# A change to a kernel

A Trainium2 kernel in Tile. Each change is traced through the code before it is run; then its result is given, and at the end why.

## The inputs

From the reference program:

~~~python
D_MODEL = 1024
BATCH = 1
SEQ = 1024
DEPTH = 2
N_MIXERS = 2
NORM_EPS = 1e-5
DILATED_GROUPS = ((128, 1), (512, 4), (2048, 16))
N_GROUPS = len(DILATED_GROUPS)
ATTN_HEADS = 8
HEAD_DIM = D_MODEL // ATTN_HEADS
ATTN_WIDTH = ATTN_HEADS * HEAD_DIM
ATTN_IN = N_GROUPS * 3 * ATTN_WIDTH
ATTN_BLOCK = 128
ROPE_THETA = 10000.0
GLA_HEADS = 4
GLA_KEY_DIM = D_MODEL // 2
GLA_VAL_DIM = D_MODEL
GLA_DK = GLA_KEY_DIM // GLA_HEADS
GLA_DV = GLA_VAL_DIM // GLA_HEADS
GLA_GATE_RANK = 16
GLA_GATE_NORMALIZER = 16.0
GLA_CHUNK = 64
GLA_IN = 2 * GLA_KEY_DIM + 2 * GLA_VAL_DIM + GLA_GATE_RANK
D_FF = 4 * D_MODEL
kernel_name = "hybrid_dilated_attn_gla_sqrelu"
_drawn_inputs = setup_inputs
def setup_inputs(seed: int = 0) -> dict:
    key = jax.random.key(seed)
    ks = jax.random.split(key, 16)
    n_attn = (DEPTH + 1) // N_MIXERS
    n_gla = DEPTH // N_MIXERS
    def w(k, shape, fan_in):
        return jax.random.normal(k, shape, jnp.float32) * (fan_in ** -0.5)
    def gain(k, shape):
        return 1.0 + 0.02 * jax.random.normal(k, shape, jnp.float32)
    return {
        "x": jax.random.normal(ks[0], (BATCH, SEQ, D_MODEL), jnp.float32),
        "norm_mix_w": gain(ks[1], (DEPTH, D_MODEL)),
        "norm_mlp_w": gain(ks[2], (DEPTH, D_MODEL)),
        "final_norm_w": gain(ks[3], (D_MODEL,)),
        "attn_w_in": w(ks[4], (n_attn, D_MODEL, ATTN_IN), D_MODEL),
        "attn_w_out": w(ks[5], (n_attn, ATTN_WIDTH, D_MODEL), ATTN_WIDTH),
        "gla_w_in": w(ks[6], (n_gla, D_MODEL, GLA_IN), D_MODEL),
        "gla_w_gate_up": w(ks[7], (n_gla, GLA_GATE_RANK, GLA_KEY_DIM), GLA_GATE_RANK),
        "gla_b_gate": 0.02 * jax.random.normal(ks[8], (n_gla, GLA_KEY_DIM), jnp.float32),
        "gla_norm_w": gain(ks[9], (n_gla, GLA_DV)),
        "gla_w_out": w(ks[10], (n_gla, GLA_VAL_DIM, D_MODEL), GLA_VAL_DIM),
        "mlp_w_up": w(ks[11], (DEPTH, D_MODEL, D_FF), D_MODEL),
        "mlp_w_down": w(ks[12], (DEPTH, D_FF, D_MODEL), D_FF),
    }
def setup_inputs(seed=0):
    import zlib
    import numpy as np
    out = dict(_drawn_inputs(seed))
    spreads = {}
    factors = {'norm_mix_w': 2.924,
     'final_norm_w': 9.054,
     'gla_b_gate': 8.0,
     'gla_norm_w': 20.291,
     'norm_mlp_w': 2.728}
    for name, (base, spread) in spreads.items():
        noise = np.random.default_rng([zlib.crc32(name.encode()), seed]).standard_normal(out[name].shape)
        drawn = base * np.exp(spread * noise) if base else spread * noise
        out[name] = __import__('jax').numpy.asarray(drawn.astype(out[name].dtype))
    for name, factor in factors.items():
        out[name] = (out[name] * factor).astype(out[name].dtype)
    return out
~~~

## The kernel

This version passes the check below. Parts that the changes do not touch are left out, as marked.

~~~python
import math
from collections import deque
from contextlib import ExitStack
import concourse.bass as bass
import concourse.tile as tile
from concourse import mybir
from concourse._compat import with_exitstack
F32 = mybir.dt.float32
F32R = mybir.dt.float32r
BF16 = mybir.dt.bfloat16
U32 = mybir.dt.uint32
AF = mybir.ActivationFunctionType
# ... lines 13 to 16 left out
P = 128
# ... lines 18 to 21 left out
HEADS = 8
HD = 128
AW = HEADS * HD
NG = 3
# ... lines 26 to 36 left out
def hybrid_trunk(ctx, tc, x, norm_mix, norm_mlp, norm_fin, a_in, a_out, g_in, g_up, g_b, g_nw,
                 g_out, m_up, m_down, tab, msk, gmask, ident_d, out):
    nc = tc.nc
    pe, act, dve, pool, sp = nc.tensor, nc.scalar, nc.vector, nc.gpsimd, nc.sync
    cst = ctx.enter_context(tc.tile_pool(name="cst", bufs=1))
    wk = ctx.enter_context(tc.tile_pool(name="wk", bufs=1))
# ... lines 43 to 46 left out
        return wk.tile(shape, dt, name=name, tag="h8", bufs=12)
    def k4(shape, dt, name):
        return wk.tile(shape, dt, name=name, tag="k4", bufs=25)
    def t2(shape, dt, name):
        return wk.tile(shape, dt, name=name, tag="t2", bufs=8)
    def r6(shape, name):
        return wk.tile(shape, F32, name=name, tag="r6", bufs=1)
    def sm(shape, name):
        return wk.tile(shape, F32, name=name, tag="sm", bufs=19)
# ... lines 56 to 70 left out
    def tick():
        now[0] += 1
        run_due()
        for _ in range(rate[0]):
# ... lines 75 to 88 left out
    class Weights:
# ... lines 90 to 109 left out
        def prep(self, eng=pool):
# ... lines 111 to 126 left out
            act.activation(hi, src, AF.Copy)
# ... lines 128 to 154 left out
    def load_norm_w(row):
        t = k4([P, D], F32, "wbc")
        sp.dma_start(t, bass.AP(tensor=row.tensor, offset=row.offset, ap=[[0, P], [1, D]]))
# ... lines 158 to 162 left out
    def split(hi, lo, src, on_act=True):
        if on_act:
            act.activation(hi, src, AF.Copy)
# ... lines 166 to 170 left out
    def rstd_of(ss, n, scale):
        v, y, t = (sm([P, n], name) for name in "vyt")
        act.activation(t, ss, AF.Ln, scale=scale, bias=eps)
        dve.tensor_scalar(v, ss, scale, EPS, op0=OP.mult, op1=OP.add)
        act.activation(y, t, AF.Exp, scale=-0.5)
# ... lines 176 to 183 left out
    def row_rstd(rows):
        n = len(rows)
        ss = sm([P, n], "ss")
        for i, r in enumerate(rows):
            junk = t2([P, D], BF16, "junk")
            act.activation(junk, r, AF.Square, accum_out=ss[:, i:i + 1])
        return rstd_of(ss, n, 1.0 / D)
    def norm_scale(rows, wbc, step=512, y=None):
        y = row_rstd(rows) if y is None else y
        xn = [k4([P, D], F32, "xn") for _ in rows]
# ... lines 194 to 207 left out
    def turn_eight(srcs):
        ps = [bank("pT") for _ in range(2)]
# ... lines 210 to 218 left out
        def at(tiles, k):
            n = 4 // len(tiles)
            return tiles[k // n][:, k % n, :]
# ... lines 222 to 228 left out
    class Halves:
        def __init__(self, xs, wbc, up, spill):
# ... lines 231 to 234 left out
            self.two = lambda name, dt: [k4([P, 2, 512], dt, name) for _ in range(2)]
# ... lines 236 to 242 left out
        def turn(self, p, pairs=(0, 2, 1, 3)):
            if p % 2 == 0 and (p // 2, 0) not in self.a:
                for k in range(2):
                    self.a[p // 2, k] = self.one("a", F32)
            xn = self.xn[p]
            if self.wbc is not None:
                for c in range(2):
                    dst = self.a[p // 2, c][0][:, :, 256 * (p % 2):256 * (p % 2) + 256]
                    dst = dst.rearrange("p k (i e t) -> p k i e t", e=2, t=64)
                    cols = [512 * c + 128 * k for k in range(4)]
                    for e, ps in enumerate(turn_eight([xn[i][:, n:n + 128] for n in cols for i in range(2)])):
                        act.activation(dst[:, :, :, e, :], ps.rearrange("p (k i t) -> p k i t", k=4, i=2), AF.Copy)
                return
            for kp in pairs:
                ps = bank("pT").rearrange("p (k t) -> p k t", k=2)
                for k in range(2):
                    for i in range(2):
                        c = 256 * kp + 128 * k
                        pe.transpose(ps[:, k, 128 * i:128 * i + 128], xn[i][:, c:c + 128], ident)
                dst = self.a[p // 2, kp // 2][0][:, 2 * (kp % 2):2 * (kp % 2) + 2, 256 * (p % 2):256 * (p % 2) + 256]
                for k in range(2):
                    act.activation(dst[:, k, :], ps[:, k, :], AF.Copy, scale=self.wcol[:, 2 * kp + k:2 * kp + k + 1])
# ... lines 265 to 276 left out
        def first_high(self, c, kp):
            ps, s = self.ps[c, kp], self.up.h[("a11", "a12")[c]]
            for k in range(2):
                n = 2 * kp + k
                act.activation(s.hi[0][:, n, :256], ps[:, k, :], AF.Copy, scale=self.wcol[:, 4 * c + n:4 * c + n + 1])
# ... lines 282 to 287 left out
        def first_keep(self, c, kp):
            ps, a = self.ps.pop((c, kp)), self.a[0, c]
            for k in range(2):
                n = 2 * kp + k
                act.activation(a[0][:, n, :256], ps[:, k, :], AF.Copy, scale=self.wcol[:, 4 * c + n:4 * c + n + 1])
        def split(self, name, src, c, hi, lo):
# ... lines 294 to 297 left out
            for x, t in pieces(c, src, s.hi):
                act.activation(t, x, AF.Copy)
            for x, t, r in pieces(c, src, s.hi, s.lo):
                dve.tensor_tensor(r, x, t.bitcast(F32), op=OP.subtract)
        def combine(self, c, to, x, y, op):
            for t, u, v in pieces(c, to, x, y):
                dve.tensor_tensor(t, u, v, op=op)
        def cut(self, name, c):
            a = self.a
            src = {"a11": a.get((0, 0)), "a12": a.get((0, 1)), "a22": a.get((1, 1)),
                   "s1": getattr(self, "s1", None), "s2": getattr(self, "s2", None),
                   "s3": a.get((1, 0)), "s4": a.get((0, 1))}[name]
# ... lines 310 to 324 left out
        def middle(self, tb):
            if tb == 3:
                self.turn(0)
# ... lines 328 to 330 left out
            elif tb == 5:
                self.turn(1)
# ... lines 333 to 335 left out
            elif tb == 7:
                self.turn(2)
# ... lines 338 to 351 left out
        def finish(self):
# ... lines 353 to 363 left out
            self.turn(3)
# ... lines 365 to 421 left out
        def finish_keys(self, low_rank):
# ... lines 423 to 432 left out
            self.turn(2)
# ... lines 434 to 442 left out
            self.turn(3)
# ... lines 444 to 507 left out
    class Ahead:
        def __init__(self, take, raw, out):
# ... lines 510 to 512 left out
            for p in range(AHEAD):
                self.plan(p)
        def plan(self, p):
# ... lines 516 to 530 left out
            def cut(hi, lo, src, *stored):
                act.activation(hi, src, AF.Copy)
# ... lines 533 to 561 left out
        def step(self):
            late = list(self.behind)
            self.behind.clear()
            for fn in late:
# ... lines 566 to 568 left out
    class Trickle:
        def __init__(self, out):
# ... lines 571 to 573 left out
            for p in range(GH):
                self.plan(p)
# ... lines 576 to 581 left out
        def rows(self, k):
            if k < 0:
                return
            raw, scale = self.raw.pop(k), gnw[:, k % 2:k % 2 + 1]
            both = [k4([P, D], F32R, n) for n in ("whi", "wlo")]
            act.activation(both[0], raw, AF.Copy, scale=scale)
            def rest():
                dve.scalar_tensor_tensor(both[1], raw, scale, both[0].bitcast(F32), op0=OP.mult, op1=OP.subtract)
                for t, to in zip(both, wout[k]):
                    sp.dma_start(to, t.bitcast(F32))
            self.behind.append(rest)
        def plan(self, p):
            r = {}
            def load():
                t = wk.tile([P, 3, 4, DK], F32, name="traw", tag="r6", bufs=1)
                x = t2([P, 4, DK], F32, "traw1")
                r.update(b11=t[:, 0], b12=t[:, 1], b22=t[:, 2], b21=x)
                for n, (k, b) in (("b11", (0, 0)), ("b21", (1, 0)), ("b22", (1, 1)), ("b12", (0, 1))):
                    sp.dma_start(r[n], cols(g_in, 512 * b + DK * p, DK, 4 * k, 4))
            def cut(src, hi, lo, i, j):
                both = k4([P, 2, 4, DK], F32R, "tb")
                h, l = both[:, 0], both[:, 1]
                act.activation(h, r[src], AF.Copy)
                def rest():
                    dve.tensor_tensor(l, r[src], h.bitcast(F32), op=OP.subtract)
                    for t, n, k in ((h, hi, i), (l, lo, j)):
                        sp.dma_start(self.out[p][PARTS.index(n)][:, 512 * k:512 * k + 512]
                                     .rearrange("p (a b) -> p a b", a=4), t.bitcast(F32))
                self.behind.append(rest)
            def less(a, b, c):
                dve.tensor_tensor(r[a], r[b], r[c], op=OP.subtract)
            def d():
                cut("b22", "d", "d", 0, 1)
                less("b11", "b12", "b11")
            def three():
                cut("b11", "bh", "bl", 1, 1)
                less("b12", "b22", "b12")
                less("b22", "b22", "b11")
            def four():
                cut("b22", "bh", "bl", 0, 0)
                less("b21", "b21", "b22")
            self.todo.extend((lambda: (load(), self.rows(2 * p - 2)), lambda: self.rows(2 * p - 1),
                              lambda: cut("b11", "ah", "al", 0, 0),
                              lambda: cut("b21", "ah", "al", 1, 1),
                              d, three,
                              lambda: (four(), self.load_rows(2 * p)),
                              lambda: cut("b12", "gh", "gl", 0, 0),
                              lambda: (cut("b21", "gh", "gl", 1, 1), self.load_rows(2 * p + 1))))
# ... lines 630 to 634 left out
    def raw_k4():
        return [k4([P, 4, 256], F32, "praw") for _ in range(2)]
# ... lines 637 to 639 left out
    class Up:
# ... lines 641 to 649 left out
        def load(self, p):
            if p < NP:
                self.raw[p] = [k4([P, 4, 256], F32, "raw") for _ in range(2)]
# ... lines 653 to 664 left out
        def cut(self, hi, lo, src):
            act.activation(hi, src, AF.Copy)
# ... lines 667 to 726 left out
        def copy(self, p, name):
            e = t2([P, 512], F32, name)
            act.activation(e, self.st[p]["X"], AF.Copy)
# ... lines 730 to 752 left out
        def add(self, p, s):
            st = self.st[p]
            if s == 1:
                c = st["c11"] = t2([P, 512], F32, "c11")
# ... lines 757 to 759 left out
            else:
                c = st["c12"] = t2([P, 512], F32, "c12")
# ... lines 762 to 827 left out
    og = [drp.tile([S, NG, HD + 2], F32, name=f"og{h}") for h in range(HEADS)]
# ... lines 829 to 832 left out
    vscr = drp.tile([S, NG, AW], F32, name="vscr")
    rscr = drp.tile([S], F32, name="rscr")
    qks = [[drp.tile([P, 2, 512], F32, name=f"qks{h}_{i}") for i in range(2)] for h in range(GH)]
    gks = [drp.tile([P, 4, S], F32, name=f"gks{h}") for h in range(GH)]
    zscr, gscr, uscr = (drp.tile([S, D], F32, name=n) for n in ("zscr", "gscr", "uscr"))
    wpre = [[[drp.tile([P, 1024], F32, name=f"wp{i}_{p}_{n}") for n in PARTS] for p in range(AHEAD)] for i in range(3)]
    wout = [tuple(drp.tile([P, D], F32, name=f"wo{k}_{n}") for n in range(2)) for k in range(KT)]
    gnw = masks[:, 132:134]
    class Values:
# ... lines 842 to 886 left out
        def rounded(self, n):
# ... lines 888 to 891 left out
            act.activation(hi, t, AF.Copy)
# ... lines 893 to 898 left out
        def product(self, n, blocks=range(4), apart=False):
# ... lines 900 to 902 left out
            if fresh and m == 0 and blocks[0] == 0:
                self.acc[s] = [bank("p" + s) for _ in range(4)]
# ... lines 905 to 914 left out
        def copy(self, name, s, t):
# ... lines 916 to 919 left out
            else:
                c = t2([P, 512], F32, name)
            act.activation(c, self.acc[s][t], AF.Copy)
            self.c[name, t] = c
        def add(self, name, s, t, g):
# ... lines 925 to 927 left out
            row = 512 * half + 128 * t
            sp.dma_start(self.put(g)[row:row + 128, 512 * quad:512 * quad + 512], c)
# ... lines 930 to 967 left out
    class RawValues(Values):
# ... lines 969 to 973 left out
        def copy(self, name, s, t):
# ... lines 975 to 978 left out
            else:
                c = t2([P, 512], F32, name)
            act.activation(c, self.acc[s][t], AF.Copy, scale=self.root(name, t))
# ... lines 982 to 986 left out
    def at(t, fn, rank=5):
        agenda.setdefault(t, []).append((rank, fn))
    def advance():
        clock[0] += 1
        for _, fn in sorted(agenda.pop(clock[0], []), key=lambda e: e[0]):
# ... lines 992 to 998 left out
    def load_values(g, h):
        v = k4([P, NB, HD], F32, "v")
        c = slice(HD * h, HD * h + HD)
        if g == 0:
            sp.dma_start(v, vscr.rearrange("(b p) g c -> p b g c", p=P)[:, :, 0, c])
        elif g == 1:
            for b in range(2):
                sp.dma_start(v.rearrange("p (r b) c -> p r b c", b=2)[:, :, b, :],
                             vscr[512 * b:512 * b + 512].rearrange("(p r) g c -> p r g c", r=4)[:, :, 1, c])
        else:
            src = vscr.rearrange("(m j q e) g c -> q m j e g c", j=4, q=2, e=2)
            for q in range(2):
                sp.dma_start(v[64 * q:64 * q + 64].rearrange("p (j e) c -> p j e c", e=2), src[q][:, :, :, 2, c])
        return v
    scale = HD ** -0.5
    class Attention:
        def __init__(self, g, h, qT, kT):
            self.g, self.h, self.qT, self.kT, self.st = g, h, qT, kT, {}
        def scores(self, j):
            ps = bank("pS").rearrange("p (i k) -> p i k", i=2)
            for i in range(2):
                b = 2 * j + i
                k0, n, m0 = keys_of(self.g, b)
                pe.matmul(ps[:, i, :128 * n], self.qT[:, 128 * b:128 * b + 128], self.kT[:, k0:k0 + 128 * n],
                          start=True, stop=True)
            self.st[j] = ps
        def soft(self, j):
            ps = self.st[j]
            tile_ = k4([P, 2, 512], F32, "pt")
            pt = tile_[:, 0, :].rearrange("p (i k) -> p i k", i=2)
            if j % 2 == 0:
                self.row = t2([P, 4, HD + 2], F32, "orow")
            for i in range(2):
                k0, n, m0 = keys_of(self.g, 2 * j + i)
                r = 2 * (j % 2) + i
                m = self.row[:, r, HD + 1:HD + 2]
                dve.tensor_tensor_reduce(pt[:, i, :128 * n], ps[:, i, :128 * n], masks[:, m0:m0 + 128 * n],
                                         -scale, 1e38, op0=OP.add, op1=OP.min, accum_out=m)
                act.activation(pt[:, i, :128 * n], pt[:, i, :128 * n], AF.Exp, scale=-1.0,
                               bias=m, accum_out=self.row[:, r, HD:HD + 1])
            self.st[j] = tile_, self.row
        def turn(self, j):
            tile_, row = self.st[j]
            pt = tile_[:, 0, :].rearrange("p (i k) -> p i k", i=2)
            ps = bank("pP")
            n = 0
            for i in range(2):
                for s in range(keys_of(self.g, 2 * j + i)[1]):
                    pe.transpose(ps[:, 128 * n:128 * n + 128], pt[:, i, 128 * s:128 * s + 128], ident)
                    n += 1
            act.activation(tile_[:, 1, :128 * n], ps[:, :128 * n], AF.Copy)
        def values(self, j):
            tile_, row = self.st.pop(j)
            g, h = self.g, self.h
            if j % 2 == 0:
                self.po = bank("pO").rearrange("p (b d) -> p b d", d=HD)
            po = self.po
            n = 0
            for i in range(2):
                k0, nk, _ = keys_of(g, 2 * j + i)
                for s in range(nk):
                    pe.matmul(po[:, 2 * (j % 2) + i, :], tile_[:, 1, 128 * n:128 * n + 128], self.v[:, k0 // 128 + s, :],
                              start=(s == 0), stop=(s == nk - 1))
                    n += 1
            if j % 2:
                act.activation(row[:, :, 0:HD], po, AF.Copy)
                to = og[h][:, g, :]
                if g == 0:
                    sp.dma_start(to.rearrange("(b p) c -> p b c", p=P)[:, 2 * j - 2:2 * j + 2, :], row)
                else:
                    for n in range(2):
                        sp.dma_start(to.rearrange("(b p r) c -> r p b c", p=P, r=4)[j - 1 + n],
                                     row[:, 2 * n:2 * n + 2, :])
        def plan(self, c, points, turn, values):
            def get():
                self.v = load_values(self.g, self.h)
            at(c + points[0] - 2, get)
            for j in range(4):
                t = c + points[j]
                at(t, lambda j=j: self.scores(j), 2)
                at(t + 1, lambda j=j: self.soft(j), 2)
                at(c + turn[j], lambda j=j: self.turn(j), 3)
                at(c + values[j], lambda j=j: self.values(j), 4)
    class Classes(Attention):
        def scores(self, j):
            if j:
                return
            self.ps = bank("pS").rearrange("p (b k) -> p b k", k=64)
            for b in range(8):
                for e in range(2):
                    sl = slice(128 * b + 64 * e, 128 * b + 64 * e + 64)
# ... lines 1090 to 1104 stand in the diff
            ps = bank("pP")
            for i in range(4):
                sl = slice(128 * i, 128 * i + 128)
                pe.transpose(ps[:, sl], self.pt[:, 0, sl], ident)
            act.activation(self.pt[:, 1, :], ps, AF.Copy)
        def values(self, j):
            if j < 3:
                return
            self.po = [bank("pO").rearrange("p (j d) -> p j d", d=HD) for _ in range(2)]
            for i in range(4):
                for q in range(2):
                    k = slice(64 * q, 64 * q + 64)
                    for e in range(2):
                        pe.matmul(self.po[q][64 * e:64 * e + 64, i, :],
                                  self.pt[k, 1, 128 * i + 64 * e:128 * i + 64 * e + 64], self.v[k, 2 * i + e, :],
# ... lines 1120 to 1128 stand in the diff
        def __init__(self, h):
            self.h = h
            self.raw, self.part, self.t, self.st = {}, {}, {}, {}
            self.count = HEADS * NG
            self.w = a_in.rearrange("(kt p) (b c) -> p kt b c", p=P, c=AW)
            self.dst = {}
        def load(self, p):
            if p < self.count:
                h, g = divmod(p, NG)
                self.raw[p] = [k4([P, 4, 256], F32, "raw") for _ in range(2)]
                for k in range(2):
                    for b in range(2):
                        sp.dma_start(self.raw[p][k][:, :, 128 * b:128 * b + 128],
                                     self.w[:, 4 * k:4 * k + 4, 3 * g + b, HD * h:HD * h + HD])
        def column(self, p, b, half, bank_, e):
            h, g = divmod(p, NG)
            c = t2([P, 512], F32, "c")
            w = t2([P, 512], F32, "cw")
            dve.tensor_tensor(c, bank_, e, op=OP.add)
            sp.dma_start(w[0:64, :], c[64:128, :])
            sp.dma_start(w[64:128, :], c[0:64, :])
            def turn():
                sl = slice(512 * half, 512 * half + 512)
                if (p, b) not in self.dst:
                    self.dst[p, b] = k4([P, S], F32, ("qT", "kT")[b])
                dst = self.dst[p, b]
                dve.tensor_tensor(w, w, ctab[:, 1, sl], op=OP.mult)
                dve.tensor_tensor(c, c, ctab[:, 0, sl], op=OP.mult)
                if g == 0:
                    dve.tensor_tensor(dst[:, sl], c, w, op=OP.add)
                else:
                    r = 4 if g == 1 else 16
                    n = 512 // r
                    o = dst.rearrange("p (r m) -> p r m", r=r)[:, :, n * half:n * half + n]
                    dve.tensor_tensor(o, c.rearrange("p (m r) -> p r m", r=r),
                                       w.rearrange("p (m r) -> p r m", r=r), op=OP.add)
            at(clock[0] + (3 if p == self.count - 1 and half else 4), turn, 6)
        def remain(self, fn):
            if self.behind:
                at(clock[0] + 1, fn, 8)
            else:
                fn()
        behind = False
        def plan(self, p):
            c = 14 * p
            st = self.st.setdefault(p, {})
            self.behind = True
            def keep(b, name):
                def fn():
                    e = t2([P, 512], F32, name)
                    act.activation(e, st[b], AF.Copy)
                    st[name] = e
                return fn
            at(c + 3, keep("X", "e1"), 0)
            at(c + 5, lambda: self.column(p, 0, 0, st["Y"], st["e1"]), 1)
            at(c + 7, keep("V", "e5"), 0)
            at(c + 9, keep("X", "e2"), 0)
            at(c + 11, lambda: self.column(p, 1, 0, st["V"], st["e2"]), 1)
            at(c + 13, keep("X", "e3"), 0)
            at(c + 13, lambda: self.column(p, 1, 1, st["X"], st["e5"]), 1)
            at(c + 15, lambda: self.column(p, 0, 1, st["Z"], st["e3"]), 1)
            if p == 0:
                for s, t in ((4, 1), (6, 3), (5, 5)):
                    at(c + t, lambda s=s: self.stage(p, s), 7)
            at(c + 3, lambda: self.load(p + 1))
            for s, t in ((0, 8), (1, 9), (2, 10), (3, 11), (4, 14), (6, 15), (5, 17)):
                at(c + t, lambda s=s: self.stage(p + 1, s), 7)
        def run_head(self, p):
            self.plan(p)
# ... lines 1198 to 1204 left out
        def follow(self, p, c, points=POINTS):
            h, g = divmod(p, NG)
# ... lines 1207 to 1209 left out
            at(c + points[0][0], begin, 0)
            a.plan(c, *points)
    def merge_load(h, half):
        rows = (h8([P, 4, NG, HD + 2], F32, "rows") if h == HEADS - 1 and half else
                r6([P, 4, NG, HD + 2], "rows"))
        sp.dma_start(rows, og[h][512 * half:512 * half + 512].rearrange("(t p) g c -> p t g c", p=P))
        return rows
    def merge_weights(rows):
        d = sm([P, 4, NG], "md")
        e = sm([P, 4, NG], "me")
        z = sm([P, 4], "mz")
        dve.tensor_reduce(z, rows[:, :, :, HD + 1], axis=AX.X, op=OP.min)
        dve.tensor_tensor(d, z.unsqueeze(2).to_broadcast([P, 4, NG]), rows[:, :, :, HD + 1], op=OP.subtract)
        act.activation(e, d, AF.Exp)
        return d, e, z
    def merge_shares(rows, d, e, z):
        dve.tensor_tensor(d, e, rows[:, :, :, HD], op=OP.mult)
        dve.tensor_reduce(z, d, axis=AX.X, op=OP.add)
        dve.reciprocal(z, z)
        dve.tensor_tensor(e, e, z.unsqueeze(2).to_broadcast([P, 4, NG]), op=OP.mult)
    def merge_scale(rows, e, t):
        for g in range(NG):
            act.activation(rows[:, t, g, 0:HD], rows[:, t, g, 0:HD], AF.Copy, scale=e[:, t, g:g + 1])
    def merge_join(rows, eng):
        o = t2([P, 4, HD], F32, "om")
        eng.tensor_tensor(o, rows[:, :, 0, 0:HD], rows[:, :, 1, 0:HD], op=OP.add)
        eng.tensor_tensor(o, o, rows[:, :, 2, 0:HD], op=OP.add)
        return o
    def merge(rows, d, e, z):
        merge_shares(rows, d, e, z)
        o12 = rows.rearrange("p t g c -> p (t g) c")[:, :, 0:HD]
        dve.tensor_tensor(o12, o12, e.rearrange("p t g -> p (t g)").unsqueeze(2).to_broadcast([P, NG * 4, HD]),
# ... lines 1242 to 1244 left out
        rows, part = {}, {}
# ... lines 1246 to 1269 left out
    def merged(h, half, o):
        if h < HEADS - 1:
            sp.dma_start(oscr[512 * half:512 * half + 512, HD * h:HD * h + HD].rearrange("(b p) c -> p b c", p=P), o)
# ... lines 1273 to 1281 left out
    def plan_merges(h, c):
        rows, part = {}, {}
        def load(half):
            rows[half] = merge_load(h, half)
        def weigh(half):
            part[half] = merge_weights(rows[half])
        def join(half):
            del part[half]
            merged(h, half, merge_join(rows.pop(half), dve))
        for half in range(2):
            t = c + 9 + 11 * half
            at(t, lambda half=half: load(half))
            if half and h == HEADS - 2:
                t += 9
            at(t + 4, lambda half=half: weigh(half), 9)
            at(t + 5, lambda half=half: merge_shares(rows[half], *part[half]), 9)
            for n in range(4):
                at(t + 6 + n, lambda half=half, n=n: merge_scale(rows[half], part[half][1], n), 9)
            at(t + 10, lambda half=half: join(half), 9)
    vals = RawValues(a_in, [(3 * g + 2) * AW for g in range(NG)], lambda g: vscr[:, g, :])
    warm = t2([P, 512], F32, "warm")
# ... lines 1303 to 1306 left out
    wcol = sm([P, KT], "wcol")
    x0 = [[k4([P, D], F32, "x0") for _ in range(2)] for _ in range(NB // 2)]
    def load_x0(p, i, sl=slice(0, D), eng=sp):
        eng.dma_start(x0[p][i][:, sl], x[0, 256 * p + 128 * i:256 * p + 128 * i + 128, sl])
    wrow = t2([P, 512], F32, "wrow")
# ... lines 1312 to 1334 left out
    def squares(half):
        ss = sums[half] = sm([P, 4], "ss")
        for t in range(4):
            row = x0[2 * half + t // 2][t % 2]
            if t % 2:
                dve.scalar_tensor_tensor(k4([P, D], F32, "junk"), row, 1.0, row, op0=OP.mult, op1=OP.mult,
                                         accum_out=ss[:, t:t + 1])
            else:
                act.activation(t2([P, D], BF16, "junk"), row, AF.Square, accum_out=ss[:, t:t + 1])
    def roots(half):
        y = vals.roots[half] = rstd_of(sums[half], 4, 1.0 / D)
    def spread(half):
        ps = bank("pT")
        pe.transpose(ps[:4, :P], vals.roots[half], ident)
        t = t2([P, 512], F32, "rrow")
        act.activation(t[:4, :P], ps[:4, :P], AF.Copy)
# ... lines 1351 to 1353 left out
    act.activation(wcol, ps[:, :KT], AF.Copy)
# ... lines 1355 to 1359 left out
    act.activation(th[:, 1, :], vals.cut[0][1][:, 1, :], AF.Copy)
# ... lines 1361 to 1384 left out
    hs.turn(1, (2, 3))
    hs.cut("a12", 1)
    hs.turn(1, (0, 1))
# ... lines 1388 to 1393 left out
    hs.turn(2, (0, 2))
    vals.product(0, [3], True)
    hs.turn(2, (1, 3))
# ... lines 1397 to 1401 left out
    hs.turn(3)
# ... lines 1403 to 1460 left out
        if n == vals.STEPS - 4:
            ctab = h8([P, 2, S], F32, "tab")
            sp.dma_start(ctab[:, 0, :], tab[:, 0, :])
            sp.dma_start(ctab[0:64, 1, :], tab[64:128, 1, :])
            sp.dma_start(ctab[64:128, 1, :], tab[0:64, 1, :])
        if n == vals.STEPS - 3:
            rrow = k4([P, S], F32, "rrow")
            sp.dma_start(rrow, bass.AP(tensor=rscr.tensor, offset=rscr.offset, ap=[[0, P], [1, S]]))
            for c in range(2):
                dve.tensor_tensor(ctab[:, c, :], ctab[:, c, :], rrow, op=OP.mult)
        if n == vals.STEPS - 2:
            heads = Heads(vals.h)
            heads.load(0)
            heads.stage(0, 0)
            heads.stage(0, 1)
        if n == vals.STEPS - 1:
            heads.stage(0, 2)
            heads.stage(0, 3)
        vals.sums(n)
        vals.prep(n + 2)
        vals.load(n + 5)
        vals.product(n)
    for t in range(4):
        vals.add("c21", "B", t, NG - 1)
    class Turned:
        def __init__(self, o, src_x):
            self.o, self.n, self.src_x, self.loaded = o, 0, src_x, set()
            self.xs = [h8([P, 2, D], F32, "xs") for _ in range(4)]
            self.t = tuple([h8([P, 4, 512], F32R, n) for _ in range(2)] for n in ("oTh", "oTl"))
        def load_x(self, tb):
            if tb < NB and tb not in self.loaded:
                self.loaded.add(tb)
                sp.dma_start(self.xs[tb // 2][:, tb % 2, :], self.src_x[128 * tb:128 * tb + 128, :])
        def parts(self, tb, k):
            return tuple(t[tb // 4][:, k, 128 * (tb % 4):128 * (tb % 4) + 128] for t in self.t)
        def turn(self, p):
            if self.n == p < 4:
                self.n += 1
                t = self.o[p]
                hi, lo = (t[p // 2][:, :, 256 * (p % 2):256 * (p % 2) + 256].rearrange(
                    "p k (i e t) -> p k i e t", e=2, t=64) for t in self.t)
                for e, ps in enumerate(turn_eight([t[:, i, 128 * k:128 * k + 128] for k in range(4) for i in range(2)])):
                    split(hi[:, :, :, e, :], lo[:, :, :, e, :], ps.rearrange("p (k i t) -> p k i t", k=4, i=2))
    ol = []
    turned = Turned(ol, x[0])
# ... lines 1506 to 1512 stand in the diff
            c = 14 * p
            at(c + 3, lambda: (ol.extend(ahead_h8(0)), W.dma(), W.dma()), 0)
            at(c + 4, lambda: (W.dma(), W.dma()), 0)
            for t in (6, 8, 9, 10):
                at(c + t, lambda: W.prep(dve), 7)
            at(c + 8, lambda: turned.turn(0), 7)
            at(c + 9, lambda: (turned.load_x(0), turned.load_x(1)))
            at(c + 11, lambda: turned.turn(1), 7)
        heads.run_head(p)
    def drain_to(mark):
        while mark not in reached:
            steps.popleft()()
            now[0] += 1
            run_due()
    def tail():
        c = clock[0]
        heads.follow(heads.count - 1, c, ((7, 7, 8, 8), (11, 11, 12, 12), (13, 13, 14, 14)))
        ol.extend(ahead_h8(1))
        load, start, finish = merges(HEADS - 1, merged)
        rows = {}
        def early(half):
            t = rows[half] = h8([P, 4, 512], F32, "ol2")
            sp.dma_start(t[:, :, 0:384], oscr[512 * half:512 * half + 512, 512:896].rearrange("(b p) c -> p b c", p=P))
        def turn(half, h):
            t_head(h, half, rows[half][:, :, HD * (h - 4):HD * (h - 4) + HD])
        def weights():
            W.early = RAW
        at(c + 1, lambda: early(0))
        at(c + 8, weights)
        at(c + 14, lambda: early(1))
        for t, half, h in ((10, 0, 4), (12, 0, 5), (14, 0, 6), (22, 1, 4), (24, 1, 5), (26, 1, 6)):
            at(c + t, lambda half=half, h=h: turn(half, h))
        at(c + 16, lambda: (load(0), load(1)), 9)
        for half, t in ((0, 22), (1, 26)):
            at(c + t, lambda half=half: start(half), 9)
        for half, t in ((0, 24), (1, 28)):
            at(c + t, lambda half=half: finish(half), 9)
        steps.extend([advance] * 44)
    tail()
    def out_proj(layer, wbc_row, o, up):
        xs, load_x = o.xs, o.load_x
        load_x(0)
        load_x(1)
        rate[0] = 2 - layer
        W.limit = 4
        W.early = RAW if layer else 0
        W.second = pool if layer else dve
        if not layer:
            o.turn(0)
# ... lines 1562 to 1571 left out
        def last_block(w):
            ps = [bank("pd") for _ in range(2)]
# ... lines 1574 to 1586 left out
        for tb in range(NB):
            if tb % 2 == 0 and not layer:
                o.turn(tb // 2 + 1)
# ... lines 1590 to 1616 left out
    class Down:
# ... lines 1618 to 1674 left out
        def product(self, n, blocks=range(4)):
# ... lines 1676 to 1678 left out
            if fresh and m == 0:
                self.acc[s] = [bank("p" + s) for _ in range(4)]
# ... lines 1681 to 1727 left out
        def hook(self, n):
            if n == 40:
                self.wbc = load_norm_w(self.next_norm)
            if self.spill is not None:
# ... lines 1732 to 1739 left out
                if n in (45, 46):
                    self.halves.turn(n - 45)
# ... lines 1742 to 1752 left out
            elif n >= 52:
                for t in (2 * (n - 52), 2 * (n - 52) + 1):
                    self.fin[t] = (sm([P, 2], "ss"), k4([P, D], F32, "fin"))
                    self.half_out(t, 1)
        def half_out(self, t, n):
# ... lines 1758 to 1760 left out
            junk = t2([P, 512], F32, "junk")
            act.activation(junk, r, AF.Square, accum_out=ss[:, n:n + 1])
# ... lines 1763 to 1765 left out
        def run_end(self):
# ... lines 1767 to 1776 left out
            def root(t):
                ss = self.fin[t][0]
                v, y, r = chain[t] = tuple(sm([P, 1], n) for n in "vyt")
                act.activation(r, ss[:, 0:1], AF.Ln, scale=1.0 / D, bias=ss[:, 1:2])
                dve.tensor_scalar(v, ss[:, 0:1], 1.0 / D, ss[:, 1:2], op0=OP.mult, op1=OP.add)
                act.activation(y, r, AF.Exp, scale=-0.5)
# ... lines 1783 to 1788 left out
            def upper(t, y):
                o = self.fin[t][1][:, 512:]
                act.activation(o, o, AF.Copy, scale=y)
# ... lines 1792 to 1820 left out
    def gate_loads():
        sp.dma_start(gm, gmask)
        sp.dma_start(bgate, g_b[0].rearrange("(h p) -> p h", p=P))
        low["raw"] = t2([P, KT, RANK], F32, "lraw")
        sp.dma_start(low["raw"], cols(g_in, 3072, RANK))
        low["up"] = t2([P, 512], F32, "gup")
        for i in range(6):
            sp.dma_start(low["up"][RANK * i:RANK * i + RANK, :], g_up[0])
    def gate_weights():
        gc = low["gc"] = wk.tile([P, 1024], F32R, name="gc", tag="r6", bufs=1)
        up = low.pop("up")
        act.activation(gc[:96, 0:512], up[:96, :], AF.Copy)
# ... lines 1833 to 1836 left out
        def thrice(dst, src):
# ... lines 1838 to 1840 left out
            act.activation(dst[:, :, :, :RANK], src, AF.Copy)
# ... lines 1842 to 1845 left out
        d = t2([P, 4, RANK], F32, "ld")
        dve.tensor_tensor(d, raw[:, 4:, :], raw[:, :4, :], op=OP.subtract)
        low["wd"] = t2([P, 4, 96], F32R, "lwd")
        thrice(low["wd"], d)
    class Keys(Up):
# ... lines 1851 to 1854 left out
        def keep(self, p, b, half, x, y):
            c = t2([P, 512], F32, "qk")
# ... lines 1857 to 1879 left out
    def low_rank(half):
# ... lines 1881 to 1888 left out
        act.activation(o[:96], ps[:96, :], AF.Copy)
# ... lines 1890 to 1894 left out
    dec = [sm([P, 3, NB], "dec") for _ in range(GH)]
    class Gate:
# ... lines 1897 to 1902 left out
        def first(self):
# ... lines 1904 to 1906 left out
            act.activation(m, z, AF.Identity, bias=bgate[:, self.h:self.h + 1])
            act.activation(a, m, AF.Abs)
            act.activation(a, a, AF.Exp, scale=-1.0)
            act.activation(a, a, AF.Ln, bias=1.0)
# ... lines 1911 to 1913 left out
        def exp(self, o, t, sign):
            act.activation(o, t, AF.Exp, scale=sign / GNORM)
# ... lines 1916 to 1923 left out
        def third(self):
            self.eb = k4([P, 2, 512], F32, "eb")
            self.es = t2([P, 512], F32, "es")
# ... lines 1927 to 1951 left out
        def store(self):
            to = gks[self.h][:, :, 512 * self.half:512 * self.half + 512]
            sp.dma_start(to[:, 0:2, :], self.eb)
            sp.dma_start(to[:, 2:4, :], self.qk)
        def plan(self, *when):
            for t, fn in zip(when, (self.first, self.second, self.third, self.load, self.keys, self.store)):
                at(t, fn, 8)
    class Silu:
# ... lines 1960 to 1964 left out
        def first(self):
            self.d = k4([P, 2, 512], F32, "gd")
            act.activation(self.d, self.z, AF.Exp, scale=-1.0)
        def second(self):
            dve.tensor_scalar(self.d, self.d, 1.0, 3e38, op0=OP.add, op1=OP.min)
        def third(self):
            e = self.e = k4([P, 2, 512], F32, "ge")
            act.activation(e, self.d, AF.Ln)
            act.activation(e, e, AF.Exp, scale=-1.0)
# ... lines 1974 to 1983 left out
        def plan(self, t):
            for n, fn in self.parts():
                at(t + n, fn, 8)
# ... lines 1987 to 1999 left out
    for n, (h, half) in enumerate(((0, 1), (1, 1), (0, 0), (1, 0))):
        Gate(h, half).plan(*(c + 16 + 3 * n + t for t in (0, 1, 3, 1, 5, 6)))
# ... lines 2002 to 2007 left out
    for t, h, half in ((0, 2, 1), (2, 3, 1), (3, 2, 0), (10, 3, 0)):
        Gate(h, half).plan(*(c + t + i for i in (0, 1, 2, 2, 4, 5)))
    for t, i, q in ((7, 0, 0), (9, 1, 0), (13, 0, 1), (15, 2, 0), (17, 3, 0)):
        Silu(i, q).plan(c + t)
    AM = []
    class Pair:
# ... lines 2014 to 2024 left out
        def apart(name):
            return [k4([P, NB, P], F32, name) for _ in range(2)]
# ... lines 2027 to 2036 left out
        def scores(self, j):
            for i in range(2):
                ps = bank("pA").rearrange("p (b c) -> p b c", c=P)
                for n in range(4):
                    b = 4 * j + n
                    pe.matmul(ps[:, n, :], self.k_m[i][:, b, :], self.q_m[i][:, b, :], start=True, stop=True)
                dve.copy_predicated(AM[i][:, 4 * j:4 * j + 4, :], gm[:, None, :].to_broadcast([P, 4, P]), ps)
        def turn(self, j):
            if j == 0:
                self.kd = [k4([P, NB, DK], F32, "kd") for _ in range(2)]
            for i in range(2):
                pk = bank("pk").rearrange("p (b d) -> p b d", d=DK)
                for n in range(4):
                    pe.transpose(pk[:, n, :], self.kT[i][:, 4 * j + n, :], ident)
                act.activation(self.kd[i][:, 4 * j:4 * j + 4, :], pk, AF.Copy)
        def update(self, b):
# ... lines 2053 to 2059 left out
            for i in range(2):
                new = self.Sb[:, i, b % 2, :]
                if b == 0:
                    act.activation(new, ps[:, i, :], AF.Copy)
# ... lines 2064 to 2067 left out
        def output(self, b):
            po = bank("pO").rearrange("p (i d) -> p i d", i=2)
            ss = sm([P, 2], "gss")
            for i in range(2):
                if b:
                    pe.matmul(po[:, i, :], self.q_s[i][:, b, :], self.st.pop((b, i)), start=True, stop=False,
                              skip_group_check=True)
                pe.matmul(po[:, i, :], AM[i][:, b, :], self.v(i, b), start=b == 0, stop=True, skip_group_check=True)
            for i in range(2):
                junk = t2([P, DV], F32, "gj")
                act.activation(junk, po[:, i, :], AF.Square, accum_out=ss[:, i:i + 1])
            return po, ss
        def root(self, ss):
            v, y, t = (sm([P, 2], n) for n in "vyt")
            dve.tensor_scalar(v, ss, 1.0 / DV, EPS, op0=OP.mult, op1=OP.add)
            act.activation(t, v, AF.Ln)
            act.activation(y, t, AF.Exp, scale=-0.5)
            return v, y, t
        def flush(self):
            if self.open is None:
                return
            b, po, (v, r, t) = self.open
# ... lines 2090 to 2096 left out
            for i in range(2):
                dve.scalar_tensor_tensor(self.y[b // 2][:, b % 2, DV * i:DV * i + DV], po[:, i, :], r[:, i:i + 1],
                                         self.G[b // 4][:, b % 4, DV * i:DV * i + DV], op0=OP.mult, op1=OP.mult)
        def step(self, b):
            po, ss = self.output(b)
            self.update(b + 1)
            self.flush()
            self.open = b, po, self.root(ss)
    one, two = Pair(0), Pair(2)
    def clear_scores():
        for _ in range(2):
# ... lines 2108 to 2116 left out
    for t, fn in ((19, lambda: one.load_keys(("k_m", "q_m", "kT"), Pair.joined)),
# ... lines 2118 to 2124 left out
                  (25, lambda: (one.turn(0), one.scores(0))),
                  (26, lambda: one.scores(1)),
                  (26, lambda: one.turn(1)),
# ... lines 2128 to 2147 left out
    def turn(p):
        ol[p] = one.y.pop(p)
        turned.turn(p)
# ... lines 2151 to 2154 left out
    turn(0)
    one.step(3)
    later = [
        lambda: one.step(4),
        lambda: (turn(1), one.step(5)),
        lambda: one.step(6),
        lambda: (turn(2), one.step(7), two.load_keys(("k_m", "q_m"), Pair.apart)),
        lambda: (one.flush(), two.load_keys(("kT", "q_s"), Pair.apart)),
        lambda: None,
        lambda: turn(3),
        lambda: (two.scores(0), two.turn(0), two.load_gates(0)),
        lambda: (two.scores(1), two.turn(1), two.update(0)),
# ... lines 2167 to 2182 left out
    def at_step(n):
        later[n]()
        for fn in extra.get(n, ()):
# ... lines 2186 to 2192 left out
def _tables():
    import numpy as np
    inv = (10000.0 ** (-np.arange(0, HD, 2, dtype=np.float64) / HD)).astype(np.float32)
# ... lines 2196 to 2227 left out
~~~

## The check

Each version is built for the chip and then run in the instruction-level simulator with its race detector on. The run must end, and the outputs must be finite and agree with the reference within bounds. A version can fail by a data race, a semaphore race, a deadlock, NaN or inf, wrong values, a read of memory that it has not written, or a refusal by the build. The simulator fills memory that was never written with NaN and refuses most reads of bytes that still belong to an earlier tile. Tile gives a tile its slot at its first write; tiles of one tag take their slots in the order in which the code first writes them, while other ready work may be reordered; a deadlock over slots is found when the kernel is built. The race detector takes semaphore waits and drains, with what follows from them, as order. Queue order serves between TensorE's matmuls and transposes, except in the row-tile case below; on another engine it does not order a compute instruction's write after an earlier compute instruction's read, whatever the distance. It also counts as data races, when nothing orders them, two engines on one PSUM bank and 32-partition quadrant, reads included; two matmuls from different row tiles of one tiling mode into one bank and quadrant; and two Pool instructions in which different Q7 cores both read or both write the same 16 partitions, the cores being counted from each operand's start partition. A wait on an engine's compute instruction covers its earlier compute instructions. Most reads of SBUF or PSUM bytes last written under another tensor's name are refused, padding included.

## Change 1, to the kernel above

~~~diff
--- before.py
+++ after.py
@@ -1090,15 +1090,15 @@
                     pe.matmul(self.ps[64 * e:64 * e + 64, b, :], self.qT[:, sl], self.kT[:, sl], start=True, stop=True,
                               tile_position=(0, 64 * e))
             self.pt = k4([P, 2, 512], F32, "pt")
-            self.rows = [t2([P, 4, HD + 2], F32, "orow") for _ in range(2)]
+            self.marks = sm([P, 2, 4, 2], "mark")
         def soft(self, j):
             pt = self.pt[:, 0, :].rearrange("p (b k) -> p b k", k=64)
             for q in range(2):
-                b, row = 2 * j + q, self.rows[q]
-                m = row[:, j, HD + 1:HD + 2]
+                b, row = 2 * j + q, self.marks[:, q, j, :]
+                m = row[:, 1:2]
                 dve.tensor_tensor_reduce(pt[:, b, :], self.ps[:, b, :], masks[:, 256:320], -scale, 1e38,
                                          op0=OP.add, op1=OP.min, accum_out=m)
-                act.activation(pt[:, b, :], pt[:, b, :], AF.Exp, scale=-1.0, bias=m, accum_out=row[:, j, HD:HD + 1])
+                act.activation(pt[:, b, :], pt[:, b, :], AF.Exp, scale=-1.0, bias=m, accum_out=row[:, 0:1])
         def turn(self, j):
             if j < 3:
                 return
@@ -1120,9 +1120,22 @@
                                   start=True, stop=True, tile_position=(64 * q, 64 * e))
             to = og[self.h][:, 2, :].rearrange("(m j q e) c -> q e m j c", j=4, q=2, e=2)
             for q in range(2):
-                act.activation(self.rows[q][:, :, 0:HD], self.po[q], AF.Copy)
+                row = t2([P, 4, HD + 2], F32, "orow")
+                dve.tensor_copy(row[:, :, HD:], self.marks[:, q])
+                act.activation(row[:, :, 0:HD], self.po[q], AF.Copy)
                 for e in range(2):
-                    sp.dma_start(to[q, e], self.rows[q][64 * e:64 * e + 64])
+                    sp.dma_start(to[q, e], row[64 * e:64 * e + 64])
+        def plan(self, c, points, turn, values):
+            late = 14 * NG if self.h < HEADS - 3 else 0
+            def get():
+                self.v = load_values(self.g, self.h)
+            at(c + (late + 3 if late else points[0] - 2), get)
+            for j in range(4):
+                t = c + points[j]
+                at(t, lambda j=j: self.scores(j), 2)
+                at(t + 1, lambda j=j: self.soft(j), 2)
+            at(c + (late + 5 if late else turn[3] + 0 * (self.h == HEADS - 2)), lambda: self.turn(3), 3)
+            at(c + (late + 8 if late else values[3] + 0 * (self.h == HEADS - 2)), lambda: self.values(3), 4)
     class Heads(Up):
         SLOTS = (0, 1, 3, 2, 6, 4, 5)
         flat = HEADS * NG
@@ -1506,7 +1519,7 @@
     for p in range(heads.count):
         h, g = divmod(p, NG)
         if g == 1 and h:
-            plan_merges(h - 1, 14 * p)
+            plan_merges(h - 1, 14 * p + (31 if h < HEADS - 2 else 20 if h < HEADS - 1 else 0))
         if p == heads.count - 1:
             for k in range(0, KT, 2):
                 add_rows(a_out, k)
~~~

### Trace

1. Hunks in order.
- `Classes.scores`: drops two `orow` tiles (tag t2) and takes `self.marks = sm([P, 2, 4, 2], "mark")` (tag sm).
- `soft`: minimum and exp sum go to `self.marks[:, q, j, 1:2]` and `[..., 0:1]`.
- `values`: takes an `orow` per q, fills its last two columns with `dve.tensor_copy`, its first 128 from `self.po[q]`, then stores.
- New `Classes.plan`: for heads 0 to 4, the load of `v`, `turn(3)` and `values(3)` move to c+45, c+47 and c+50. Scores and soft stay.
- `plan_merges` start: +31 for merged heads 0 to 4, +20 for head 5, +0 for head 6.

2. Shapes and columns. `marks[:, q, j, :]` is [P,2]. `row[:, 1:2]` and `row[:, 0:1]` are [P,1], which fit `accum_out` and `bias`. `row[:, :, HD:]` of [P,4,130] is [P,4,2], and `self.marks[:, q]` is [P,4,2]. The sum lands in column 128 and the minimum in 129. `merge_weights` reads `HD + 1` for the minimum and `merge_shares` reads `HD` for the sum, so the meanings agree. The copy is fp32, SBUF to SBUF, on VectorE, hence legal.

3. Is every byte of `marks` and `row` written before it is read? For j=0, q=0 and 1 write marks [q,0,:]; a middle trip, j=2, writes [q,2,:]; j=3 writes the last. All 16 floats per partition are covered, on 128 partitions, since `self.ps` is filled for e=0 and e=1. `row` gets columns 128 and 129 from the copy and 0 to 127 from `act.activation(row[:, :, 0:HD], self.po[q], AF.Copy)`. Then `row[64 * e:64 * e + 64]` is stored. Nothing unwritten leaves.

4. Ordering of the new copy. VectorE reads the sums that ScalarE accumulated and the minima that VectorE wrote. The Trainium skill's VectorE page warns that program order does not protect a read after a write on that engine. Here both are accesses to a Tile-managed tile, so Tile generates the semaphore waits. ScalarE and VectorE write disjoint columns of `row`, and the DMA depends on both writers. No manual wait was removed by the diff, and `po` keeps its readers.

5. Does the overriding `plan` still reach all the work? The old plan called `turn(j)` and `values(j)` for every j, but both return when `j < 3`; only the third call mattered. `self.g` and `self.h` come from `Attention.__init__`. In the tail, h=7 gives late=0: load at c+5, scores at 7, 7, 8, 8 (only j=0 acts), soft at 8, 8, 9, 9, turn at 12, values at 14. This is the same as before. The factor `0 * (...)` adds nothing. For late heads, soft precedes c+47 under the printed structure; `POINTS` itself is left out.

6. Can a merge read `og[h]` before group 2 is written? The start value used by `run_head` for `follow` is in left-out lines. The tail uses c = `clock[0]` after the last head step, which matches 14(p+1). For head h', p = 3h'+2, so c = 42(h'+1), and late values run at c+50. `plan_merges` runs at p = 3(h'+1)+1 with start 14p+31 = 42(h'+1)+45, and half 0 loads at +9, that is c+54. So 50 comes before 54. If c were 14p instead, the margin grows to 18. Head 4, the last late one: c=210, store at 260, load at 264.

7. Head 5 is not late: c=252, merge start 14·19+20=286, load at 295, or c+43. The old load stood at c+23 and followed the same values time, so the new one is later still. Head 6 keeps start 308 and load 317.

8. Do merges collide in tag r6 with one slot? Head 4: load 264, join 274, load 275, join 285. Head 5: load 295, join 305, load 306, join 316. Head 6: load 317, join 327, load 328, join 347 (with the 9 extra). Head 7 loads half 0 at 352. Each join issues before the next load, so the single slot turns over without nesting; head 5 to head 6 is the closest, at one tick.

9. Are merged results written before they are read from `oscr`? Heads 0 to 3 finish by 213+30=243, ahead of `ahead_h8(0)` at 14·23+3=325. `early(0)` at 337 needs head 6 half 0, joined at 327. `early(1)` at 350 needs head 5 half 1 (316) and head 6 half 1 (347). Code order stays writer first; `oscr` is a Tile tensor as far as its use shows, its declaration being left out.

10. Slots of sm and t2. A mark is 64 bytes, below the `dec` tile's 96, so the slot does not grow. Near c+50, where one head's marks give way to the next head's, they are at most two. Alongside stand three merge statistics; the printed users stay far under 19 in this phase. For t2, the pair of `orow` used to live from scores to values and now lives only within values, so pressure falls.

11. Slots of k4, 25. `pt` now lives from scores to c+50, and its release needs `v`, a k4 tile first written at c+45. Could the pool fill with tiles that all need a later k4 tile? The old window held `pt` and `v` together; now one extra `pt` lives across the next two groups. `v` lives for five ticks instead of many, and `qT` and `kT` still release after scores. The net growth is about one tile. The tiles of `stage` are in left-out lines, so the total cannot be formed. Tiles such as `raw` and `qT` are released by work already issued or soon due, which does not depend on the held `pt`. No cycle shows in the printed lines.

12. PSUM. `self.ps` is released after soft as before. `turn` takes one `pP` bank, and `values` takes two `pO` banks later, possibly beside an open `Attention.po`. An open `po` closes with its own j odd matmuls and copy, needing nothing of this head. The two row tiles q=0 and 1 still write separate tiles `self.po[q]`, so no bank is shared across row tiles.

13. Weighing. Values, coverage and DRAM order all close. The riskiest new access is the merge load of `og` after the delayed store; 31+9 against 50 closes it, with four ticks in hand. The remaining doubt is a k4 slot cycle, which is possible but unsupported by printed lines. The forecast is a pass.

Verdict before the run: it passes the check (chance of passing: 75 in 100).

### Result

The version passed the check. It also gave the right result on a Trainium2 chip.

## Why change 1 passed

A near version deadlocked:

~~~text
DeadlockException: Deadlock detected!
Tile rows_6923 (needed by I-6924, InstDMACopy from kernel.py::1228) is waiting for a slot of tag 'r6' of pool 'wk' (bufs=1); all of that tag's slots are held by rows_6904.
If the tiles on a line above must be live at the same time, raise bufs= for their tag or give some of them another tag.
  line 2237, in kernel: with _tile.TileContext(nc) as tc:
~~~

From that version to this one:

~~~diff
--- before.py
+++ after.py
@@ -1130,11 +1130,11 @@
             def get():
                 self.v = load_values(self.g, self.h)
-            at(c + (late + 4 if late else points[0] - 2), get)
+            at(c + (late + 3 if late else points[0] - 2), get)
             for j in range(4):
                 t = c + points[j]
                 at(t, lambda j=j: self.scores(j), 2)
                 at(t + 1, lambda j=j: self.soft(j), 2)
-            at(c + (late + 6 if late else turn[3]), lambda: self.turn(3), 3)
-            at(c + (late + 8 if late else values[3]), lambda: self.values(3), 4)
+            at(c + (late + 5 if late else turn[3] + 0 * (self.h == HEADS - 2)), lambda: self.turn(3), 3)
+            at(c + (late + 8 if late else values[3] + 0 * (self.h == HEADS - 2)), lambda: self.values(3), 4)
     class Heads(Up):
         SLOTS = (0, 1, 3, 2, 6, 4, 5)
@@ -1520,5 +1520,5 @@
         h, g = divmod(p, NG)
         if g == 1 and h:
-            plan_merges(h - 1, 14 * p + (30 if h < HEADS - 2 else 0))
+            plan_merges(h - 1, 14 * p + (31 if h < HEADS - 2 else 20 if h < HEADS - 1 else 0))
         if p == heads.count - 1:
             for k in range(0, KT, 2):
~~~

The place most likely to break was tag `r6`, declared in `r6` with `bufs=1`. Each half that `plan_merges` plans takes it at `merge_load` and frees it only after `merge_join`, ten ticks later, or nineteen for head 6's second half.

In the near version, `plan_merges(h - 1, 14 * p + (30 if h < HEADS - 2 else 0))` starts head 4 at 224+30=254. Its halves load at 263 and 274 and join at 273 and 284. Head 5 starts at 266+0 and loads at 275, while head 4's second half still holds the slot. The message reports such a wait without naming heads: `rows_6923` waits for `r6`, held by `rows_6904`. In the printed schedule of the near version, the only such overlap of two `rows` tiles is head 5's first half against head 4's second.

The rule is in the code and the message: one slot, and the holder's later reads are traced after the write that waits for it and, with `tc.manual_schedule()` keeping each engine's written order, stand behind it.

In this version `20 if h < HEADS - 1` starts head 5 at 286. Head 4 loads at 264 and 275 and joins at 274 and 285. Head 5 loads at 295 and 306 and joins at 305 and 316. Head 6, started at 308, loads at 317 and 328, joining at 327 and 347. Every load follows the earlier join.

The trace in hindsight. Step 8 decided it: its `r6` times recount exactly and cover the near version's failure, though step 13 ranks another access as riskiest.

Step 5 and step 13 each hold a false statement, and neither changes the forecast. Step 5 says "only the third call mattered"; the call that matters has j = 3, which is the fourth, and the new `plan` makes it. Step 13 says "31+9 against 50 closes it, with four ticks in hand". 31+9 is 40, below 50; the load stands at 14+31+9=54, as step 6 has it, so the four ticks hold.

Step 6 rests on the left-out start of `follow`, step 9 on the left-out `ahead_h8`, and steps 10 and 11 on `POINTS` and uncounted tiles. The pass settles that tags k4, sm and t2 give no build deadlock. The chip also gave the right result.

To carry over. When the planned steps of a Tile kernel under `tc.manual_schedule()` are shifted by different amounts per iteration, list the first write and last use of every tile in a one-slot tag at each place where the shift changes, and check that no next write falls before the previous last use.
